# A change to a kernel

A Trainium2 kernel in raw Bass. Each change is traced through the code before it is run; then its result is given, and at the end why.

## The inputs

From the reference program:

~~~python
D_MODEL = 2048
BATCH = 1
SEQ = 512
DEPTH = 1
CTX_LEN = 256
GRID_W = 64
N_DIR = 2
D_MIX = D_MODEL
SSD_WIDTH = D_MIX // 2
GDN_WIDTH = D_MIX - SSD_WIDTH
SSD_HEAD_DIM = 64
SSD_HEADS = SSD_WIDTH // SSD_HEAD_DIM
SSD_GROUPS = 2
SSD_HEADS_PER_GROUP = SSD_HEADS // SSD_GROUPS
SSD_STATE = 128
SSD_CONV_DIM = SSD_WIDTH + 2 * SSD_GROUPS * SSD_STATE
GDN_HEAD_DIM = 128
GDN_HEADS = GDN_WIDTH // GDN_HEAD_DIM
GDN_CONV_DIM = 3 * GDN_WIDTH
CONV_K = 5
CHUNK = 128
EPS = 1e-6
OFF_XBC = D_MIX
OFF_DT = OFF_XBC + SSD_CONV_DIM
OFF_QKV = OFF_DT + N_DIR * SSD_HEADS
OFF_BETA = OFF_QKV + GDN_CONV_DIM
OFF_ALPHA = OFF_BETA + N_DIR * GDN_HEADS
IN_DIM = OFF_ALPHA + N_DIR * GDN_HEADS
DEPTH_2 = 2
N_MEM = 256
W_MEM = D_MODEL // 4
W_CONV = (D_MODEL - W_MEM) // 2
W_DIFF = D_MODEL - W_MEM - W_CONV
W_MIX = W_CONV + W_DIFF + W_MEM
CONV_GROUP_DIM = 128
CONV_GROUPS = W_CONV // CONV_GROUP_DIM
CONV_WIDTH = 3
DIFF_V_DIM = 128
DIFF_HALF_DIM = 64
MEM_HEAD_DIM = 128
def setup_inputs(seed=0):
    out = dict(first_inputs(seed))
    for name, value in second_inputs(seed + 1).items():
        if name != "x":
            out[name + "_2"] = value
    return out
def setup_inputs(seed=0):
    import zlib
    import numpy as np
    out = dict(_drawn_inputs(seed))
    spreads = {}
    factors = {'c_ctx': 3.634,
     'b_ada': 3.205,
     'conv_ssd_b': 5.177,
     'ssd_d': 3.224,
     'ssd_norm_w': 2.763,
     'gdn_norm_w': 4.775,
     'conv_b_2': 6.095,
     'diff_q_norm_g_2': 7.679,
     'diff_k_norm_g_2': 8.0,
     'lambda_k2_2': 5.373,
     'diff_head_norm_g_2': 7.5,
     'mem_norm_g_2': 8.0,
     'mem_q_norm_g_2': 8.0,
     'mem_k_norm_g_2': 8.0}
    for name, (base, spread) in spreads.items():
        noise = np.random.default_rng([zlib.crc32(name.encode()), seed]).standard_normal(out[name].shape)
        drawn = base * np.exp(spread * noise) if base else spread * noise
        out[name] = jnp.asarray(drawn.astype(out[name].dtype))
    for name, factor in factors.items():
        out[name] = (out[name] * factor).astype(out[name].dtype)
    return out
~~~

## The kernel

This version passes the check below. Parts that the changes do not touch are left out, as marked.

~~~python
import numpy as np
import concourse.bass as bass
from concourse import mybir
from contextlib import ExitStack
F32 = mybir.dt.float32
F32R = mybir.dt.float32r
BF16 = mybir.dt.bfloat16
ACT = mybir.ActivationFunctionType
ALU = mybir.AluOpType
AX = mybir.AxisListType
P = 128
D = 2048
KT = D // P
LAT, CTX = 512, 256
TOK = LAT + CTX
# ... lines 16 to 18 left out
SSD_W, SSD_H, SSD_P, SSD_N, SSD_G = 1024, 16, 64, 128, 2
GDN_W, GDN_H = 1024, 8
# ... lines 21 to 26 left out
LCH, CCH = LAT // P, CTX // P
NCH = LCH + CCH
SCAN = ([LCH + c for c in range(CCH)] + list(range(LCH)),
        [LCH + c for c in range(CCH)][::-1] + list(range(LCH))[::-1])
BETA0, ALPHA0 = 2 * SSD_H, 2 * SSD_H + 2 * GDN_H
# ... lines 32 to 40 left out
NLEVEL = 7
# ... lines 42 to 97 left out
    def sb(self, name, shape, dt=F32):
        return self.ctx.enter_context(self.nc.sbuf_tensor(f"{self.name}_{name}", shape, dt))
# ... lines 100 to 104 left out
def bc(ap, n, at):
    v = ap.unsqueeze(at)
    shape = list(v.shape)
    shape[at] = n
    return v.to_broadcast(shape)
# ... lines 110 to 114 left out
    for rows in ROWS:
# ... lines 116 to 129 left out
def front(nc, dr, cols, c_lat, ident, x_sb, rs, unit_stage, unit_loaded, obuf, kv_stored):
    UK, UN, DEEP, SLOTS = 2, KT // 2, 6, 4
    NB, NK, LEAD, AHEAD = 2 * D // 512, LAYERS * 2 * W_MEM // 512, 4, 6
# ... lines 133 to 157 left out
        rows = ph.sb("rows", [4, 2, 512])
# ... lines 159 to 163 left out
        turned, mst = ph.pb("turned"), ph.pb("mst")
# ... lines 165 to 305 left out
                def take(b):
                    dve.wait_ge(unit_done, last_of["a", b] + 1)
                    if b >= 2:
                        dve.wait_ge(mod_turned, b - 1)
                    dve.tensor_copy(rows[:, b % 2, :], acc[b % 2][0:4, :]).then_inc(row_ready, 1)
# ... lines 311 to 380 left out
Q_NA, Q_EA, Q_ETOT, Q_DT, Q_DTEND = range(5)
Q_BETA, Q_NEA, Q_BEND = Q_DT, Q_DT, Q_DTEND
NQ = 5
W_UK = 4
W_U = KT // W_UK
W_DEEP, W_LEAD = 5, 3
# ... lines 387 to 394 left out
    for t, (kind, n) in enumerate(W_TILES):
# ... lines 396 to 407 left out
def project_and_scan(nc, dr, cols, c_lat, x, stage, w_loaded, wg, kv_stored, tq, ident):
    UK, DEEP, SLOTS, OB = W_UK, W_DEEP, 4, 3
    GW, HG = SSD_W // SSD_G, SSD_H // SSD_G
    W = NCH * NSMALL
    tile_no = {tile: t for t, tile in enumerate(W_TILES)}
    LEAD = W_LEAD
# ... lines 414 to 482 left out
        lg, a, tot = (area[:, 8 * TOK + n * W:8 * TOK + (n + 1) * W] for n in range(3))
        cum = area[:, 8 * TOK + 3 * W:8 * TOK + 3 * W + 3 * P].rearrange("p (n q) -> p n q", n=3)
        E = area[:, 0:2048].rearrange("p (j d c q) -> p j d c q", j=2, d=2, c=LCH)
# ... lines 486 to 508 left out
        turned, taken, cb_done, cb_taken = ph.sem("turned"), ph.sem("taken"), ph.sem("cb_done"), ph.sem("cb_taken")
# ... lines 510 to 958 left out
                def take(e):
                    kind, n, part = e
                    dve.wait_ge(turned, turn_no[e] + 1)
                    if kind == "y":
                        dve.wait_ge(evacuated, tile_no["z", n] + 1)
                        dve.tensor_tensor(zt[:, n % 4, :], tb[:], zt[:, n % 4, :], ALU.mult).then_inc(taken, 1)
                        return
                    c0, nch = (0, LCH) if part == 0 else (LCH, CCH)
                    dst = b_tok[:, c0:c0 + nch, :] if kind == "b" else x_tok[:, c0:c0 + nch, n % 4 * P:(n % 4 + 1) * P]
                    dve.tensor_copy(dst, tb[:, 0:nch * P].rearrange("p (c e) -> p c e", c=nch)).then_inc(taken, 1)
# ... lines 969 to 1062 left out
def gdn(nc, dr, cols, tq, ident):
    HG = 4
    NG = GDN_H // HG
    GW = HG * P
    LV = NLEVEL - 1
# ... lines 1068 to 1083 stand in the diff
        if i + 1 < NG:
# ... lines 1085 to 1094 stand in the diff
        return divmod(s, NCH)
    def lat_before(s):
        i, t = split_step(s)
        return i * LCH + max(0, t - CCH)
# ... lines 1099 to 1103 left out
    with Phase(nc, "gdn") as ph:
        qT, kT, vT = ph.sb("qT", [P, HG, LAT]), ph.sb("kT", [P, HG, TOK]), ph.sb("vT", [P, HG, TOK])
        zT = ph.sb("zT", [P, HG, LAT])
        sk, sq = ph.sb("sk", [P, HG, LAT]), ph.sb("sq", [P, HG, LAT])
        k_tok, v_tok = ph.sb("k_tok", [P, NCH, GW]), ph.sb("v_tok", [P, NCH, GW])
        kk, kq = ph.sb("kk", [P, NCH, GW]), ph.sb("kq", [P, LCH, GW])
        E = ph.sb("E", [P, 2, HG, NCH, P])
# ... lines 1111 to 1120 stand in the diff
        PT, V, X, Y = ([ph.pb(f"{n}{d}") for d in range(2)] for n in ("PT", "V", "X", "Y"))
        def two(name):
            return [ph.sem(f"{name}{d}") for d in range(2)]
        c_loaded, eps_ready, tt_zeroed = ph.sem("c_loaded"), ph.sem("eps_ready"), ph.sem("tt_zeroed")
# ... lines 1125 to 1128 left out
        kc_root, kl_root, q_root = (ph.sem(n) for n in ("kc_root", "kl_root", "q_root"))
        kc_unit, kl_unit, q_unit = (ph.sem(n) for n in ("kc_unit", "kl_unit", "q_unit"))
        item_done, item_a, item_d = ph.sem("item_done"), ph.sem("item_a"), ph.sem("item_d")
        es_ready, at_ready, a1_ready, tb0_ready, attn_ready = (two(n) for n in ("es_ready", "at_ready", "a1_ready", "tb0_ready", "attn_ready"))
        pm_done, q_ready, t0_ready, upd_done, ev_done = (two(n) for n in ("pm_done", "q_ready", "t0_ready", "upd_done", "ev_done"))
        tb_ready = two("tb_ready")
        ks_done, qs_done, r_ready, y_done, vp_ready, vn_ready = (
            two(n) for n in ("ks_done", "qs_done", "r_ready", "y_done", "vp_ready", "vn_ready"))
        ds_done, av_done, s_ready, oq_done, o_done = (two(n) for n in ("ds_done", "av_done", "s_ready", "oq_done", "o_done"))
        o_zeroed, osq_ready, var_ready, std_ready, o_normed = (ph.sem(n) for n in ("o_zeroed", "osq_ready", "var_ready", "std_ready", "o_normed"))
        stored = ph.sem("stored")
        def per_head(ap):
            return ap.rearrange("p (h e) -> p h e", h=HG)
        def narrow(h):
            return slice(h * HALF, (h + 1) * HALF)
        def narrow_t(h):
            return slice(BW + h * HALF, BW + (h + 1) * HALF)
        def late(d):
            return slice((1 - d) * HALF, (2 - d) * HALF)
        def across(rows):
            return HALVES[1 - HALVES.index(rows)]
        def q_rows(rows, v):
            return across(rows) if v >= 2 else rows
        def new_tt_rows(rows, v):
            return rows if v == LV - 1 else across(rows)
        def early(d):
            return slice(d * HALF, (d + 1) * HALF)
        def block_at(h, part):
            return slice(h * P + part.start, h * P + part.stop)
        def col(q, i, c, d, h, first, n=1):
            at = i * HG + first + d * GDN_H + h
            return tq[:, q, c, at:at + n]
        def wait_taken(eng, e):
            eng.wait_ge(item_d if e[1] in ON_DVE else item_a, taken_no[e])
# ... lines 1163 to 1169 left out
        with nc.Block() as block:
            @block.sync
            def _(sp):
                def rows(src, i, at):
                    return src[at + i * GW:at + (i + 1) * GW, :].rearrange("(k p) t -> p k t", p=P)
                def load_ctx(i):
                    if i:
                        for d in range(2):
                            sp.wait_ge(ks_done[d], 1 + (i - 1) * (NCH - 1))
                        sp.wait_ge(item_done, item_no[i - 1, "kk", 5] + 1)
                        sp.wait_ge(item_done, item_no[i - 1, "k", 5] + 1)
                    sp.dma_start(kT[:, :, LAT:TOK], rows(dr.kvT, i, 0)[:, :, LAT:TOK]).then_inc(kc_loaded, 16)
                    for d in range(2):
                        if i:
                            sp.wait_ge(es_ready[d], (i - 1) * NCH + 2)
                        at = ALPHA0 + d * GDN_H + i * HG
                        sp.dma_start(ctx_part(d), dr.arow[at:at + HG, LAT:TOK].partition_broadcast(P)).then_inc(ec_loaded, 16)
                def load_v(i):
                    if i:
                        sp.wait_ge(item_done, item_no[i - 1, "v", 3] + 1)
                    sp.dma_start(vT[:], rows(dr.kvT, i, GDN_W)).then_inc(v_loaded, 16)
                def load_lat(i):
                    for d in range(2):
                        if i:
                            sp.wait_ge(attn_ready[d], LCH * i)
                            sp.wait_ge(es_ready[d], NCH * i)
                        at = ALPHA0 + d * GDN_H + i * HG
                        sp.dma_start(lat_part(d), dr.arow[at:at + HG, 0:LAT].partition_broadcast(P)).then_inc(el_loaded, 16)
                    if i:
                        for d in range(2):
                            sp.wait_ge(ks_done[d], (NCH - 1) * i)
                        sp.wait_ge(item_done, item_no[i - 1, "kq", 2] + 1)
                    sp.dma_start(kT[:, :, 0:LAT], rows(dr.kvT, i, 0)[:, :, 0:LAT]).then_inc(kl_loaded, 16)
# ... lines 1203 to 1230 left out
            def _(pool):
                for d in range(2):
                    op = pool.memset(TT[:, d], 0.0)
                op.then_inc(tt_zeroed, 1)
                pool.wait_ge(c_loaded, 64)
                def decayed(s):
                    i, t = split_step(s)
                    for d in range(2):
                        c = chunk(s, d)
                        if c >= LCH:
# ... lines 1241 to 1260 stand in the diff
                decayed(0)
                begin(0)
                for s in range(STEPS):
# ... lines 1264 to 1282 stand in the diff
                    i, kind, c = e
                    n = item_no[e]
                    bank = Y[n % 2]
                    if n >= 2:
                        wait_taken(pe, order[n - 2])
# ... lines 1288 to 1307 left out
                    if kind in ("v", "k", "kk", "kq"):
                        for h in range(HG):
                            out, at = bank[:, h * P:(h + 1) * P], slice(c * P, (c + 1) * P)
                            if kind in ("v", "k"):
# ... lines 1312 to 1356 stand in the diff
                        mm = pe.matmul(bank[:, h * P:(h + 1) * P], lhs(h), rhs[:, h * P:(h + 1) * P], start=True, stop=True)
                    mm.then_inc(sem, 1)
                def scan(d, s, part):
# ... lines 1360 to 1362 left out
                    if part == 1 and t:
                        pe.wait_ge(s_ready[d], states_before(s))
                        pe.wait_ge(o_done[d], lat_before(s))
                        heads_product(X[d], lambda h: kT[:, h, at], S[:, d, :], ks_done[d])
                    if part == 2 and lat:
                        pe.wait_ge(r_ready[d], s + 1)
# ... lines 1369 to 1375 stand in the diff
                            pe.wait_ge(o_done[d], lat_before(s))
                        heads_product(X[d], lambda h: TT[:, d, s % 2, h * P:(h + 1) * P], r[:, d, :], y_done[d])
                    if part == 4 and t < NCH - 1:
                        pe.wait_ge(vp_ready[d], states_before(s) + 1)
                        if lat:
                            pe.wait_ge(vn_ready[d], lat_before(s) + 1)
                        wait_taken(pe, (i, "k", c))
                        heads_product(X[d], lambda h: k_tok[:, c, h * P:(h + 1) * P], vp[:, d, :], ds_done[d])
                    if part == 5 and lat:
                        pe.wait_ge(vn_ready[d], lat_before(s) + 1)
# ... lines 1386 to 1417 stand in the diff
            def _(act):
                act.wait_ge(eps_ready, 1)
                def take(e):
# ... lines 1421 to 1423 left out
                    bank = Y[item_no[e] % 2]
                    act.wait_ge(item_done, item_no[e] + 1)
                    if kind in ("v", "k"):
# ... lines 1427 to 1430 left out
                        op = act.activation(item_target(e), bank[:], ACT.Copy)
                    if kind == "cs":
                        op = act.activation(sk[:, 2 * c:2 * c + 2, 0:CTX], bank[:].rearrange("p (h t) -> p h t", h=2), ACT.Ln, bias=eps[:, 1:2])
                    if kind == "ks":
# ... lines 1435 to 1457 stand in the diff
                        act.wait_ge(kl_unit, 2 * i)
                    act.activation(sk[:, :, 0:CTX], kT[:, :, LAT:TOK], ACT.Square).then_inc(kc_squared, 1)
                def root_ctx(i):
                    act.drain()
                    act.activation(sk[:, :, 0:CTX], sk[:, :, 0:CTX], ACT.Exp, scale=-0.5).then_inc(kc_root, 1)
                def decay_ctx(i, d):
                    act.wait_ge(ec_shifted[d], i + 1)
                    act.activation(ctx_part(d), ctx_part(d), ACT.Exp).then_inc(ec_ready[d], 1)
                def decay_lat(i, d, half):
                    act.wait_ge(el_shifted[d], i + 1)
                    part = lat_part(d)[:, PAIRS[half], :]
                    act.activation(part, part, ACT.Exp).then_inc(el_ready[d], 1)
                def square_k(i, half):
                    act.wait_ge(kl_loaded, 16 * (i + 1))
                    act.wait_ge(kc_unit, i + 1)
                    act.activation(sk[:, PAIRS[half], :], kT[:, PAIRS[half], 0:LAT], ACT.Square).then_inc(kl_squared, 1)
                def square_q(i, half):
                    act.wait_ge(q_loaded, 16 * (i + 1))
                    if i:
                        act.wait_ge(q_unit, 2 * i)
                    act.activation(sq[:, PAIRS[half], :], qT[:, PAIRS[half], :], ACT.Square).then_inc(q_squared, 1)
                def root(t, half, sem):
                    act.drain()
                    act.activation(t[:, PAIRS[half], :], t[:, PAIRS[half], :], ACT.Exp, scale=-0.5).then_inc(sem, 1)
                def square_o(i, n, half):
                    for d in range(2):
                        act.wait_ge(o_done[d], LCH * i + (3 if n < 2 else LCH))
                    if i:
                        act.wait_ge(o_normed, LCH * i)
                    for h in range(HG)[PAIRS[half]]:
                        op = act.activation(osq[:], o[:, ENDS[n], h * P:(h + 1) * P], ACT.Square, accum_out=var[:, n * HG + h:n * HG + h + 1])
                        act.drain()
                    op.then_inc(osq_ready, 1)
                def root_o(i, first, last):
                    act.wait_ge(var_ready, i * LCH + last)
# ... lines 1493 to 1547 stand in the diff
                    take(e)
                root_ctx(0)
                for d in range(2):
                    decay_ctx(0, d)
                for e in first_items[2:]:
# ... lines 1553 to 1571 stand in the diff
                            square_o(NG - 1, n, half)
                    root_o(NG - 1, 2 * pair, 2 * pair + 2)
            @block.vector
            def _(dve):
# ... lines 1576 to 1579 left out
                def take(e):
                    i, kind, c = e
                    if kind not in ON_DVE:
# ... lines 1583 to 1588 stand in the diff
                        dve.scalar_tensor_tensor(out=zT[:, c, :], in0=bank[:], scalar=cols[:, COL["gdn_norm_w"]:COL["gdn_norm_w"] + 1],
                                                 in1=zT[:, c, :], op0=ALU.mult, op1=ALU.mult).then_inc(item_d, 1)
                        return
                    if kind == "kq" and i:
                        for d in range(2):
                            dve.wait_ge(attn_ready[d], LCH * i)
                    dve.tensor_copy(item_target(e), bank[:]).then_inc(item_d, 1)
# ... lines 1596 to 1600 left out
                def shift_ctx(i, n):
                    d, h = divmod(n, HG)
                    if n == 0:
                        dve.wait_ge(ec_loaded, 32 * (i + 1))
                    op = shift(i, d, h, range(LCH, NCH))
                    if h == HG - 1:
                        op.then_inc(ec_shifted[d], 1)
                def shift_lat(i, n):
                    d, h = divmod(n, HG)
                    if n == 0:
                        dve.wait_ge(el_loaded, 32 * (i + 1))
                    op = shift(i, d, h, range(LCH))
                    if h == HG - 1:
                        op.then_inc(el_shifted[d], 1)
# ... lines 1615 to 1621 left out
                def unit_q(i, half):
                    dve.wait_ge(q_root, 2 * i + half + 1)
                    part = PAIRS[half]
                    dve.tensor_tensor(qT[:, part, :], qT[:, part, :], sq[:, part, :], ALU.mult).then_inc(q_unit, 1)
                def weighted(s, d, heads):
                    i, t = split_step(s)
                    c = chunk(s, d)
                    if heads[0] == 0:
                        wait_taken(dve, (i, "kk", c))
                        dve.drain()
# ... lines 1632 to 1662 stand in the diff
                    lat = c < LCH
                    tiles = [(h, slice(h * P, (h + 1) * P)) for h in range(HG)]
# ... lines 1665 to 1713 left out
                def normalise(n):
                    c = ENDS[n]
                    dve.tensor_tensor(per_head(o[:, c, :]), per_head(o[:, c, :]), bc(var[:, n * HG:(n + 1) * HG], P, 2), ALU.mult).then_inc(o_normed, 1)
                for n in range(2 * HG):
                    shift_ctx(0, n)
                unit_ctx(0)
                for e in first_items:
# ... lines 1721 to 1769 stand in the diff
                    normalise(first)
                    normalise(first + 1)
                for e in last_items:
# ... lines 1773 to 1783 left out
LEAD_TILES, LEAD_K = 4, 4
# ... lines 1785 to 1793 left out
UK = KT // 2
# ... lines 1795 to 1804 left out
        for j, (t, half) in enumerate(UNITS):
# ... lines 1806 to 1821 left out
def layers(nc, dr, cols, c_lat, ident, rs, x, x_rs):
    NQ_ALL = LAYERS * NU
    NG = D // 512
# ... lines 1825 to 1829 left out
    DEEP, SLOTS, LEAD = 4, 4, 3
# ... lines 1831 to 1840 left out
        for t, (kind, _) in enumerate(TILES):
# ... lines 1842 to 1848 left out
        at = [(7, "mk", 0), (11, "mk", 1)]
# ... lines 1850 to 1855 left out
        for beat, kind, n in sorted(at):
# ... lines 1857 to 1866 left out
        at = [(7, "mv", 0), (8, "mv", 1)]
# ... lines 1868 to 1871 left out
        for beat, kind, n in sorted(at):
# ... lines 1873 to 1887 left out
        qs, ks, vT = four[:, 0, :], four[:, 1, :], four[:, 2, :]
# ... lines 1889 to 1896 left out
        PT = room[:, 5120:6144].rearrange("p (j k q) -> p j k q", j=2, k=LCH)
        sq = room[:, 6144:7168].rearrange("p (j t) -> p j t", j=2)
# ... lines 1899 to 1908 left out
        ones, half = ph.sb("ones", [P, P]), ph.sb("half", [P, P])
# ... lines 1910 to 1925 left out
        rs_ready, mk_ready, q_ready, k_ready, mq_ready = (ph.sem(n) for n in ("rs_ready", "mk_ready", "q_ready", "k_ready", "mq_ready"))
        scored, score_read, max_ready, exp_done, p_ready = (ph.sem(n) for n in ("scored", "score_read", "max_ready", "exp_done", "p_ready"))
        turned, taken, pv_done, y_taken, y_done = (ph.sem(n) for n in ("turned", "taken", "pv_done", "y_taken", "y_done"))
# ... lines 1929 to 2712 left out
def program(nc, dr):
    with Phase(nc, "all") as whole:
        cols = whole.sb("cols", [P, NCOL])
        ident = whole.sb("ident", [P, P])
# ... lines 2717 to 2728 left out
        with Phase(nc, "stream") as ph:
            x, x_rs = ph.sb("x", [P, KT, LAT]), ph.sb("x_rs", [P, LAT])
            layers(nc, dr, cols, c_lat, ident, rs, x, x_rs)
def kernel(**inputs):
# ... lines 2733 to 2739 stand in the diff
        a = np.ascontiguousarray(a)
        arrays[f"in_{name}_dram"] = a
# ... lines 2742 to 2752 left out
~~~

## The check

Each version is built for the chip and then run in the instruction-level simulator with its race detector on. The run must end, and the outputs must be finite and agree with the reference within bounds. A version can fail by a data race, a semaphore race, a deadlock, NaN or inf, wrong values, a read of memory that it has not written, or a refusal by the build. The simulator fills memory that was never written with NaN and refuses most reads of bytes that still belong to an earlier tile.

## Change 1, to the kernel above

~~~diff
--- before.py
+++ after.py
@@ -1068,16 +1068,23 @@
     BW = HG * HALF
     HALVES = (slice(0, HALF), slice(HALF, P))
     STEPS = NG * NCH
-    ITEMS = {(0, 0): [("v", 4), ("v", 5)], (0, 1): [("k", 4), ("k", 5)], (0, 2): [("v", 0), ("v", 1)], (0, 3): [("v", 2), ("v", 3)],
-             (0, 4): [("ks", h) for h in range(4)], (0, 5): [("qs", h) for h in range(4)],
-             (1, 1): [("kk", 0), ("kk", 3)], (1, 2): [("kk", 1), ("kk", 2)],
-             (1, 3): [("k", 0), ("k", 1)], (1, 4): [("k", 2), ("k", 3)],
-             (1, 5): [("kq", 0), ("kq", 3)], (1, 6): [("kq", 1), ("kq", 2)]}
-    EARLY = {(4, 0): [("cs", 0), ("cs", 1)], (4, 4): [("kk", 4)], (4, 5): [("kk", 5)]}
-    FINISH = {(2, 1): [("o", 0), ("o", 1)], (2, 2): [("o", 2), ("o", 3)]}
+    SLOTS = range(1, LV)
+    NS = LV - 1
+    ITEMS = {(0, 1): [("v", 4), ("v", 5)], (0, 2): [("k", 4), ("k", 5)], (0, 3): [("v", 0)],
+             (0, 4): [("ks", 0), ("ks", 1)], (0, 5): [("ks", 2), ("ks", 3)],
+             (1, 1): [("qs", h) for h in range(4)], (1, 2): [("kk", 0), ("kk", 3)], (1, 3): [("kk", 1), ("kk", 2)],
+             (1, 4): [("k", 0), ("k", 3)], (1, 5): [("kq", 0), ("kq", 3)],
+             (2, 1): [("kq", 1), ("kq", 2)], (2, 4): [("v", 3)], (2, 5): [("v", 1), ("v", 2)],
+             (3, 1): [("k", 1)], (3, 2): [("k", 2)]}
+    EARLY = {(4, 1): [("cs", 0), ("cs", 1)], (4, 4): [("kk", 4)], (4, 5): [("kk", 5)]}
+    FINISH = {(2, 2): [("o", 0), ("o", 1)], (2, 3): [("o", 2), ("o", 3)]}
+    SHIFTS = ({(0, 1): (0, 1), (0, 2): (2, 3), (0, 3): (4, 5), (0, 4): (6, 7)},
+              {(0, 1): (2,), (0, 2): (3,), (0, 3): (4, 5), (0, 4): (6,), (0, 5): (7,)})
+    SHIFTS_NEXT = {(5, 4): (0,), (5, 5): (1,)}
+    CTX_SHIFTS = {(2, 4): (0,), (2, 5): (1,), (3, 1): (2,), (3, 2): (3,), (3, 3): (4,), (3, 4): (5,), (3, 5): (6, 7)}
     ENDS = (1, 2, 0, 3)
     PAIRS = (slice(0, 2), slice(2, 4))
-    ON_DVE = ("kk", "kq", "o")
+    ON_DVE = ("kk", "kq", "o", "lg")
     def items_at(s, v):
         i, t = divmod(s, NCH)
         out = [(i,) + e for e in ITEMS.get((t, v), ())]
@@ -1085,10 +1092,15 @@
             out += [(i + 1,) + e for e in EARLY.get((t, v), ())]
         if i:
             out += [(i - 1,) + e for e in FINISH.get((t, v), ())]
+        if s and v == 1:
+            out += [(s - 1, "lg", 0)]
         return out
+    def last_update(s, v):
+        return [(s - 1, "lu", 0)] if s and v == 2 else []
     first_items = [(0,) + e for v in sorted(EARLY) for e in EARLY[v]]
+    last_levels = [(STEPS - 1, "lg", 0), (STEPS - 1, "lu", 0)]
     last_items = [(NG - 1,) + e for v in sorted(FINISH) for e in FINISH[v]]
-    order = first_items + [e for s in range(STEPS) for v in range(NLEVEL) for e in items_at(s, v)] + last_items
+    order = first_items + [e for s in range(STEPS) for v in SLOTS for e in last_update(s, v) + items_at(s, v)] + last_levels + last_items
     item_no = {e: n for n, e in enumerate(order)}
     taken_no = {e: sum((f[1] in ON_DVE) == (e[1] in ON_DVE) for f in order[:n + 1]) for n, e in enumerate(order)}
     def split_step(s):
@@ -1111,10 +1123,12 @@
         neg, strict = ph.sb("neg", [P, 2, P]), ph.sb("strict", [P, 2, P])
         level = ph.sb("level", [P, 2, LV, HALF])
         ones = ph.sb("ones", [P, P])
-        AT = ph.sb("AT", [P, 2, 2, GW])
+        AT = ph.sb("AT", [P, 2, 3, GW])
         TU, Q = ph.sb("TU", [P, 2, 2, 2 * BW]), ph.sb("Q", [P, 2, BW])
+        QL = ph.sb("QL", [P, BW])
         TT = ph.sb("TT", [P, 2, 2, GW])
-        attn, r, vn, vp, S = (ph.sb(n, [P, 2, GW]) for n in ("attn", "r", "vn", "vp", "S"))
+        attn = ph.sb("attn", [P, 2, 2, GW])
+        r, vn, vp, S = (ph.sb(n, [P, 2, GW]) for n in ("r", "vn", "vp", "S"))
         o = ph.sb("o", [P, LCH, GW])
         var, osq = ph.sb("var", [P, LCH * HG]), ph.sb("osq", [P, P])
         eps = ph.sb("eps", [P, 2])
@@ -1241,20 +1255,20 @@
                             pool.wait_ge(ec_ready[d], i + 1)
                         else:
                             pool.wait_ge(el_ready[d], 2 * i + 2)
-                        if s >= 2:
-                            pool.wait_ge(pm_done[d], (s - 1) * NLEVEL)
-                        pool.tensor_tensor(per_head(AT[:, d, s % 2, :]), E[:, d, :, c, :], bc(strict[:, d, :], HG, 1), ALU.mult)\
+                        if s >= 3:
+                            pool.wait_ge(item_done, item_no[s - 3, "lg", 0] + 1)
+                        pool.tensor_tensor(per_head(AT[:, d, s % 3, :]), E[:, d, :, c, :], bc(strict[:, d, :], HG, 1), ALU.mult)\
                             .then_inc(es_ready[d], 1)
                 def begin(s):
                     for d in range(2):
-                        at = per_head(AT[:, d, s % 2, :])
+                        at = per_head(AT[:, d, s % 3, :])
                         pool.wait_ge(at_ready[d], s + 1)
                         pool.tensor_tensor(at, at, bc(ident[:], HG, 1), ALU.add).then_inc(a1_ready[d], 1)
                         pool.drain()
                         if s >= 2:
-                            pool.wait_ge(y_done[d], s - 1)
+                            pool.wait_ge(item_done, item_no[s - 2, "lg", 0] + 1)
                         for rows in HALVES:
-                            op = pool.tensor_tensor(per_head(TU[rows, d, s % 2, BW:2 * BW]), per_head(AT[rows, d, s % 2, :])[:, :, rows],
+                            op = pool.tensor_tensor(per_head(TU[rows, d, s % 2, BW:2 * BW]), per_head(AT[rows, d, s % 3, :])[:, :, rows],
                                                     bc(level[rows, 1 - d, 0, :], HG, 1), ALU.mult)
                         op.then_inc(tb0_ready[d], 1)
                         pool.drain()
@@ -1264,19 +1278,20 @@
                     i, t = split_step(s)
                     if s + 1 < STEPS:
                         decayed(s + 1)
-                    if t == CCH:
-                        if i:
-                            pool.wait_ge(item_done, item_no[i - 1, "o", HG - 1] + 1)
-                        pool.memset(o[:], 0.0).then_inc(o_zeroed, 1)
                     for d in range(2):
                         c = chunk(s, d)
                         if c < LCH:
                             if t == CCH and d == 0:
                                 wait_taken(pool, (i, "kq", 2))
-                            pool.wait_ge(av_done[d], lat_before(s))
-                            pool.tensor_tensor(per_head(attn[:, d, :]), E[:, d, :, c, :], per_head(kq[:, c, :]), ALU.mult).then_inc(attn_ready[d], 1)
+                            if lat_before(s):
+                                pool.wait_ge(av_done[d], lat_before(s) - 1)
+                            pool.tensor_tensor(per_head(attn[:, d, s % 2, :]), E[:, d, :, c, :], per_head(kq[:, c, :]), ALU.mult).then_inc(attn_ready[d], 1)
                     if s + 1 < STEPS:
                         begin(s + 1)
+                    if t == CCH:
+                        if i:
+                            pool.wait_ge(item_done, item_no[i - 1, "o", HG - 1] + 1)
+                        pool.memset(o[:], 0.0).then_inc(o_zeroed, 1)
             @block.tensor
             def _(pe):
                 def item(e):
@@ -1312,45 +1327,49 @@
                                 mm = pe.transpose(out, (vT if kind == "v" else kT)[:, h, at], ident[:])
                             else:
                                 mm = pe.matmul(out, kT[:, h, at], (kT if kind == "kk" else qT)[:, h, at], start=True, stop=True)
+                    if kind == "lg":
+                        for d in range(2):
+                            pe.wait_ge(ev_done[d], (i + 1) * NS)
+                        for h in range(HG):
+                            for d in range(2):
+                                mm = pe.matmul(bank[late(d), narrow(h)], AT[early(d), d, i % 3, block_at(h, late(d))],
+                                               TU[early(d), d, i % 2, narrow(h)], start=True, stop=True)
+                    if kind == "lu":
+                        wait_taken(pe, (i, "lg", 0))
+                        for d in range(2):
+                            pe.wait_ge(tb_ready[d], (i + 1) * NS)
+                        for h in range(HG):
+                            for d in range(2):
+                                mm = pe.matmul(bank[early(d), narrow(h)], QL[late(d), narrow(h)], TT[late(d), d, i % 2, block_at(h, late(d))],
+                                               start=True, stop=True)
                     if kind == "o":
                         for n in range(LCH):
                             mm = pe.transpose(bank[:, n * P:(n + 1) * P], o[:, n, c * P:(c + 1) * P], ident[:])
                     mm.then_inc(item_done, 1)
                 def grow(d, s, v):
-                    if v == 0:
-                        pe.wait_ge(a1_ready[d], s + 1)
-                        pe.wait_ge(q_ready[d], s * LV)
-                    elif v == 1:
+                    if v == 1:
                         pe.wait_ge(t0_ready[d], s + 1)
+                        pe.wait_ge(q_ready[d], s * NS)
                     else:
-                        pe.wait_ge(ev_done[d], s * LV + v - 1)
+                        pe.wait_ge(ev_done[d], s * NS + v - 1)
                     for h in range(HG):
-                        if v == LV:
-                            mm = pe.matmul(PT[d][late(d), narrow(h)], AT[early(d), d, s % 2, block_at(h, late(d))], TU[early(d), d, s % 2, narrow(h)],
+                        for rows in HALVES:
+                            mm = pe.matmul(PT[d][q_rows(rows, v), narrow(h)], AT[rows, d, s % 3, block_at(h, rows)], TU[rows, d, s % 2, narrow(h)],
                                            start=True, stop=True)
-                            continue
-                        for rows in HALVES:
-                            right = ident[rows, rows] if v == 0 else TU[rows, d, s % 2, narrow(h)]
-                            mm = pe.matmul(PT[d][q_rows(rows, v), narrow(h)], AT[rows, d, s % 2, block_at(h, rows)], right, start=True, stop=True)
                     mm.then_inc(pm_done[d], 1)
                 def update(d, s, v):
-                    pe.wait_ge(q_ready[d], s * LV + v)
+                    pe.wait_ge(q_ready[d], s * NS + v)
                     if v == 1:
                         pe.wait_ge(tb0_ready[d], s + 1)
-                    pe.wait_ge(ev_done[d], s * LV + v - 1)
-                    pe.wait_ge(tb_ready[d], s * (LV - 1) + v - 1)
-                    if v == LV:
-                        for h in range(HG):
-                            mm = pe.matmul(V[d][early(d), narrow(h)], Q[late(d), d, narrow(h)], TT[late(d), d, s % 2, block_at(h, late(d))],
-                                           start=True, stop=True)
-                    else:
-                        for h in range(HG):
-                            for rows in HALVES:
-                                q = q_rows(rows, v)
-                                pe.matmul(PT[d][rows, narrow_t(h)], TU[q, d, s % 2, narrow_t(h)], Q[q, d, narrow(h)], start=True, stop=True)
-                            for rows in HALVES:
-                                q = q_rows(rows, v)
-                                mm = pe.matmul(V[d][new_tt_rows(rows, v), narrow(h)], Q[q, d, narrow(h)], TU[q, d, s % 2, narrow_t(h)], start=True, stop=True)
+                    pe.wait_ge(ev_done[d], s * NS + v - 1)
+                    pe.wait_ge(tb_ready[d], s * NS + v - 1)
+                    for h in range(HG):
+                        for rows in HALVES:
+                            q = q_rows(rows, v)
+                            pe.matmul(PT[d][rows, narrow_t(h)], TU[q, d, s % 2, narrow_t(h)], Q[q, d, narrow(h)], start=True, stop=True)
+                        for rows in HALVES:
+                            q = q_rows(rows, v)
+                            mm = pe.matmul(V[d][new_tt_rows(rows, v), narrow(h)], Q[q, d, narrow(h)], TU[q, d, s % 2, narrow_t(h)], start=True, stop=True)
                     mm.then_inc(upd_done[d], 1)
                 def heads_product(bank, lhs, rhs, sem):
                     for h in range(HG):
@@ -1369,7 +1388,7 @@
                         heads_product(X[d], lambda h: qT[:, h, at], S[:, d, :], qs_done[d])
                     if part == 3:
                         pe.wait_ge(r_ready[d], s + 1)
-                        pe.wait_ge(ev_done[d], (s + 1) * LV)
+                        wait_taken(pe, (s, "lu", 0))
                         if lat:
                             pe.wait_ge(oq_done[d], lat_before(s) + 1)
                         if t == 0:
@@ -1386,32 +1405,33 @@
                         pe.wait_ge(attn_ready[d], lat_before(s) + 1)
                         if t < NCH - 1:
                             pe.wait_ge(s_ready[d], states_before(s) + 1)
-                        heads_product(X[d], lambda h: attn[:, d, h * P:(h + 1) * P], vn[:, d, :], av_done[d])
+                        heads_product(X[d], lambda h: attn[:, d, s % 2, h * P:(h + 1) * P], vn[:, d, :], av_done[d])
                 pe.wait_ge(c_loaded, 64)
                 for e in first_items:
                     item(e)
                 for s in range(STEPS):
-                    for v in range(NLEVEL):
-                        with_scan = s and 1 <= v <= 5
+                    for v in SLOTS:
                         grow(0, s, v)
-                        if v:
-                            if v >= 2:
-                                update(1, s, v - 1)
+                        if v >= 2:
+                            update(1, s, v - 1)
                         elif s:
-                            update(1, s - 1, LV)
-                        if with_scan:
+                            update(1, s - 1, NS)
+                        if s:
                             scan(0, s - 1, v)
-                        if v:
-                            update(0, s, v)
+                        for e in last_update(s, v):
+                            item(e)
+                        update(0, s, v)
                         grow(1, s, v)
-                        if with_scan:
+                        if s:
                             scan(1, s - 1, v)
                         for e in items_at(s, v):
                             item(e)
-                update(1, STEPS - 1, LV)
+                update(1, STEPS - 1, NS)
                 for part in range(1, 6):
                     for d in range(2):
                         scan(d, STEPS - 1, part)
+                    for e in last_levels[part - 1:part]:
+                        item(e)
                 for e in last_items:
                     item(e)
             @block.scalar
@@ -1435,23 +1455,20 @@
                         op = act.activation(sk[:, c, :], bank[:], ACT.Ln, bias=eps[:, 1:2])
                     if kind == "qs":
                         op = act.activation(sq[:, c, :], bank[:], ACT.Ln, bias=eps[:, 0:1], scale=float(P))
+                    if kind == "lu":
+                        for d in range(2):
+                            op = act.activation(per_head(TT[early(d), d, i % 2, :])[:, :, late(d)], per_head(bank[early(d), 0:BW]), ACT.Copy)
                     op.then_inc(item_a, 1)
                 def evacuate(d, s, v):
-                    act.wait_ge(upd_done[d], s * LV + v)
-                    if v < LV - 1:
-                        act.activation(TU[:, d, s % 2, 0:BW], PT[d][:, BW:2 * BW], ACT.Copy).then_inc(ev_done[d], 1)
+                    act.wait_ge(upd_done[d], s * NS + v)
+                    act.activation(TU[:, d, s % 2, 0:BW], PT[d][:, BW:2 * BW], ACT.Copy).then_inc(ev_done[d], 1)
+                    if v < NS:
                         act.activation(TU[:, d, s % 2, BW:2 * BW], V[d][:, 0:BW], ACT.Copy).then_inc(tb_ready[d], 1)
                         return
-                    elif v < LV:
-                        act.wait_ge(tt_zeroed, 1)
-                        act.activation(TU[:, d, s % 2, 0:BW], PT[d][:, BW:2 * BW], ACT.Copy).then_inc(ev_done[d], 1)
-                        for rows in HALVES:
-                            op = act.activation(per_head(TT[rows, d, s % 2, :])[:, :, rows], per_head(V[d][rows, 0:BW]), ACT.Copy)
-                        op.then_inc(tb_ready[d], 1)
-                        return
-                    else:
-                        op = act.activation(per_head(TT[early(d), d, s % 2, :])[:, :, late(d)], per_head(V[d][early(d), 0:BW]), ACT.Copy)
-                    op.then_inc(ev_done[d], 1)
+                    act.wait_ge(tt_zeroed, 1)
+                    for rows in HALVES:
+                        op = act.activation(per_head(TT[rows, d, s % 2, :])[:, :, rows], per_head(V[d][rows, 0:BW]), ACT.Copy)
+                    op.then_inc(tb_ready[d], 1)
                 def square_ctx(i):
                     act.wait_ge(kc_loaded, 16 * (i + 1))
                     if i:
@@ -1493,55 +1510,43 @@
                     part = var[:, first * HG:last * HG]
                     act.activation(part, part, ACT.Sqrt).then_inc(std_ready, last - first)
                 def at_middle(i, t, v):
-                    if i and (t, v) == (0, 1):
-                        square_o(i - 1, 0, 0)
-                    if i and (t, v) == (0, 2):
-                        square_o(i - 1, 1, 0)
-                    if (t, v) == (0, 4):
-                        square_k(i, 1)
-                    if (t, v) == (0, 5):
-                        square_q(i, 0)
-                    if (t, v) == (0, 6):
-                        root(sk, 0, kl_root)
-                    if (t, v) == (1, 0):
-                        decay_lat(i, 0, 0)
-                    if (t, v) == (1, 2):
-                        decay_lat(i, 1, 1)
-                    if (t, v) == (1, 3):
-                        root(sq, 1, q_root)
-                    if i and (t, v) == (1, 4):
-                        square_o(i - 1, 2, 1)
-                    if i and (t, v) == (1, 5):
-                        square_o(i - 1, 3, 1)
-                    if i + 1 < NG and (t, v) == (4, 1):
-                        root_ctx(i + 1)
-                    if i + 1 < NG and t == 4 and v in (4, 5):
-                        decay_ctx(i + 1, v - 4)
-                def before_items(i, t, v):
-                    if (t, v) == (0, 5):
-                        square_q(i, 1)
-                def at_end(i, t, v):
-                    if i and (t, v) == (0, 1):
-                        square_o(i - 1, 0, 1)
-                    if i and (t, v) == (0, 2):
-                        square_o(i - 1, 1, 1)
+                    if i and t == 0 and v in (1, 2):
+                        square_o(i - 1, v - 1, 0)
                     if (t, v) == (0, 3):
                         square_k(i, 0)
-                    if (t, v) == (0, 6):
-                        root(sk, 1, kl_root)
-                    if (t, v) == (1, 0):
-                        decay_lat(i, 0, 1)
+                    if (t, v) == (0, 4):
+                        square_q(i, 0)
+                    if t == 0 and v in (4, 5):
+                        decay_lat(i, 0, v - 4)
+                    if (t, v) == (0, 5):
+                        root(sk, 0, kl_root)
                     if (t, v) == (1, 1):
                         decay_lat(i, 1, 0)
+                        decay_lat(i, 1, 1)
                     if (t, v) == (1, 2):
                         root(sq, 0, q_root)
-                    if i and (t, v) == (1, 3):
-                        square_o(i - 1, 2, 0)
-                    if i and (t, v) == (1, 4):
-                        square_o(i - 1, 3, 0)
+                    if i and t == 1 and v in (3, 4):
+                        square_o(i - 1, v - 1, 0)
+                    if i + 1 < NG and (t, v) == (4, 2):
+                        root_ctx(i + 1)
+                    if i + 1 < NG and t == 4 and v in (3, 4):
+                        decay_ctx(i + 1, v - 3)
+                def at_end(i, t, v):
+                    if i and t == 0 and v in (1, 2):
+                        square_o(i - 1, v - 1, 1)
+                    if (t, v) == (0, 3):
+                        square_k(i, 1)
+                    if (t, v) == (0, 4):
+                        square_q(i, 1)
+                    if (t, v) == (0, 5):
+                        root(sk, 1, kl_root)
+                    if (t, v) == (1, 2):
+                        root(sq, 1, q_root)
+                    if i and t == 1 and v in (3, 4):
+                        square_o(i - 1, v - 1, 1)
                     if i and (t, v) == (1, 5):
                         root_o(i - 1, 0, LCH)
-                    if i + 1 < NG and (t, v) == (3, 6):
+                    if i + 1 < NG and (t, v) == (3, 5):
                         square_ctx(i + 1)
                 square_ctx(0)
                 for e in first_items[0:2]:
@@ -1553,19 +1558,21 @@
                     take(e)
                 for s in range(STEPS):
                     i, t = split_step(s)
-                    for v in range(NLEVEL):
+                    for v in SLOTS:
                         if v >= 2:
                             evacuate(1, s, v - 1)
-                        elif v == 0 and s:
-                            evacuate(1, s - 1, LV)
+                        elif s:
+                            evacuate(1, s - 1, NS)
+                        for e in last_update(s, v):
+                            take(e)
                         at_middle(i, t, v)
-                        if v:
-                            evacuate(0, s, v)
-                        before_items(i, t, v)
+                        evacuate(0, s, v)
                         for e in items_at(s, v):
                             take(e)
                         at_end(i, t, v)
-                evacuate(1, STEPS - 1, LV)
+                evacuate(1, STEPS - 1, NS)
+                for e in last_levels:
+                    take(e)
                 for pair in range(2):
                     for n in (2 * pair, 2 * pair + 1):
                         for half in range(2):
@@ -1583,6 +1590,9 @@
                         return
                     bank = Y[item_no[e] % 2]
                     dve.wait_ge(item_done, item_no[e] + 1)
+                    if kind == "lg":
+                        dve.tensor_scalar(QL[:], bank[:, 0:BW], -1.0, None, ALU.mult).then_inc(item_d, 1)
+                        return
                     if kind == "o":
                         if c == 0:
                             dve.wait_ge(z_loaded, 16 * (i + 1))
@@ -1632,31 +1642,28 @@
                         dve.wait_ge(es_ready[d], s + 1)
                     for h in heads:
                         at = slice(h * P, (h + 1) * P)
-                        op = dve.scalar_tensor_tensor(out=AT[:, d, s % 2, at], in0=AT[:, d, s % 2, at], scalar=col(Q_BETA, i, c, d, h, BETA0),
+                        op = dve.scalar_tensor_tensor(out=AT[:, d, s % 3, at], in0=AT[:, d, s % 3, at], scalar=col(Q_BETA, i, c, d, h, BETA0),
                                                       in1=kk[:, c, at], op0=ALU.mult, op1=ALU.mult)
                     if heads[-1] == HG - 1:
                         op.then_inc(at_ready[d], 1)
+                def turned(d, s):
+                    dve.wait_ge(tb0_ready[d], s + 1)
+                    dve.transpose(TU[:, d, s % 2, 0:BW], TU[:, d, s % 2, BW:2 * BW]).then_inc(t0_ready[d], 1)
                 def weighted_at(s, t, v):
                     if t == 1:
-                        if v == 3:
-                            weighted(s, 0, range(HG))
-                        if v in (4, 5):
-                            weighted(s, 1, range(HG)[PAIRS[v - 4]])
-                    elif 2 <= v <= 5:
-                        d, half = divmod(v - 2, 2)
+                        if v in (3, 4):
+                            weighted(s, v - 3, range(HG))
+                    elif v < NS:
+                        d, half = divmod(v - 1, 2)
                         weighted(s, d, range(HG)[PAIRS[half]])
+                    if v == NS:
+                        for d in range(2):
+                            turned(d, s)
                 def masked(d, s, v):
-                    dve.wait_ge(pm_done[d], s * NLEVEL + v + 1)
-                    if v == 0:
-                        dve.tensor_tensor(per_head(TU[:, d, s % 2, 0:BW]), per_head(PT[d][:, 0:BW]), bc(level[:, d, 0, :], HG, 1), ALU.mult)\
-                            .then_inc(t0_ready[d], 1)
-                        return
+                    dve.wait_ge(pm_done[d], s * NS + v)
                     if v == 1 and s:
-                        dve.wait_ge(upd_done[d], s * LV)
-                    if v < LV:
-                        dve.tensor_tensor(per_head(Q[:, d, :]), per_head(PT[d][:, 0:BW]), bc(level[:, d, v, :], HG, 1), ALU.mult).then_inc(q_ready[d], 1)
-                    else:
-                        dve.tensor_scalar(Q[late(d), d, :], PT[d][late(d), 0:BW], -1.0, None, ALU.mult).then_inc(q_ready[d], 1)
+                        dve.wait_ge(upd_done[d], s * NS)
+                    dve.tensor_tensor(per_head(Q[:, d, :]), per_head(PT[d][:, 0:BW]), bc(level[:, d, v, :], HG, 1), ALU.mult).then_inc(q_ready[d], 1)
                 def scan(d, s, part):
                     i, t = split_step(s)
                     c = chunk(s, d)
@@ -1721,49 +1728,48 @@
                     take(e)
                 for d in range(2):
                     weighted(0, d, range(HG))
+                for d in range(2):
+                    turned(d, 0)
                 for s in range(STEPS):
                     i, t = split_step(s)
-                    for v in range(NLEVEL):
-                        with_scan = s and 1 <= v <= 5
+                    for v in SLOTS:
                         masked(0, s, v)
-                        if with_scan:
+                        if s:
                             scan(0, s - 1, v)
                         masked(1, s, v)
-                        if with_scan:
+                        if s:
                             scan(1, s - 1, v)
                         for e in items_at(s, v):
                             take(e)
                         if s + 1 < STEPS:
                             weighted_at(s + 1, t, v)
-                        if t == 0 and v >= 4:
-                            shift_lat(i, 2 * (v - 4))
-                            shift_lat(i, 2 * (v - 4) + 1)
-                        if (t, v) == (0, 6):
+                        for n in SHIFTS[min(i, 1)].get((t, v), ()):
+                            shift_lat(i, n)
+                        if i + 1 < NG:
+                            for n in SHIFTS_NEXT.get((t, v), ()):
+                                shift_lat(i + 1, n)
+                        if (t, v) == (0, 5):
                             unit_k(i, 0)
-                        if (t, v) == (1, 0):
+                        if (t, v) == (1, 1):
                             unit_k(i, 1)
-                            shift_lat(i, 6)
-                            shift_lat(i, 7)
                         if t == 1 and v in (3, 4):
                             unit_q(i, v - 3)
                         if i and (t, v) == (1, 5):
                             variance(i - 1, 0, LCH)
-                        if i and (t, v) == (1, 6):
+                        if i and (t, v) == (2, 1):
                             reciprocals(i - 1, 0, LCH)
-                            normalise(0)
-                            normalise(1)
-                        if i and (t, v) == (2, 0):
-                            normalise(2)
-                            normalise(3)
-                        if i + 1 < NG and t == 3:
-                            shift_ctx(i + 1, v)
-                        if i + 1 < NG and (t, v) == (4, 0):
-                            shift_ctx(i + 1, 7)
+                            for n in range(LCH):
+                                normalise(n)
+                        if i + 1 < NG:
+                            for n in CTX_SHIFTS.get((t, v), ()):
+                                shift_ctx(i + 1, n)
                         if i + 1 < NG and (t, v) == (4, 3):
                             unit_ctx(i + 1)
                 for part in range(1, 6):
                     for d in range(2):
                         scan(d, STEPS - 1, part)
+                    for e in last_levels[part - 1:part]:
+                        take(e)
                 for first in (0, 2):
                     variance(NG - 1, first, first + 2)
                     reciprocals(NG - 1, first, first + 2)
@@ -2733,7 +2739,7 @@
     import types as _types
     import concourse.bacc as _bacc
     from concourse.bass_utils import run_bass_kernel_spmd as _run
-    nc = _bacc.Bacc("TRN2", target_bir_lowering=False, num_devices=1)
+    nc = _bacc.Bacc("TRN2", target_bir_lowering=False, num_devices=1, dynamic_dma_scratch_size=8192)
     arrays, dr = {}, {}
     laid_out = {name: inputs[name] for name in INPUTS} | front_inputs(inputs)
     for name, a in laid_out.items():
~~~

### Trace

1. Hunks in order.
   - Schedule: `SLOTS` is 1..5, `NS` is 5, the `ITEMS`, `EARLY` and `FINISH` tables move, and "lg" and "lu" become items in `order`.
   - Buffers: `AT` goes to 3 slots, `attn` to 2, and `QL` is new.
   - Pool: `decayed` and `begin` wait on "lg" items, the `attn` wait is loosened, and the memset of `o` moves after `begin`.
   - PE: level 0 of `grow` goes. The last level becomes "lg" and "lu" through the `Y` banks. `grow` and `update` count by `NS`.
   - ACT: "lu" writes `TT`, and `evacuate` always copies from `PT`. `at_middle` and `at_end` are rearranged.
   - DVE: "lg" writes `QL`, `turned` transposes `TU`, and the shifts are rescheduled.
   - Builder: `dynamic_dma_scratch_size=8192`.

2. Does the blockwise transpose replace level 0? `dve.transpose(TU[:, d, s % 2, 0:BW], TU[:, d, s % 2, BW:2 * BW])` works on 32×32 blocks, as the Trainium skill's VectorE page states. The source places `AT[rows]...[:, :, rows]` masked by `level[..., 0, :]`, so row p of a half meets column p of that half. If level 0 pairs neighbouring rows, as the first of seven doublings from 1 to 128, each pair lies in a diagonal 32-block and other blocks hold zeros. The lines that build `level` are left out. Nothing printed contradicts the result.

3. Three slots of `AT`: `decayed(3)` overwrites slot 0 after `item_no[0, "lg", 0] + 1`. Item lg(0) is issued at step 1, slot 1, after every `grow` of step 0, and it is the last reader of that slot. For s=11, lg(8) is issued in step 9, while pool asks for it in its step-10 pass. Closed without a cycle.

4. `TU` slot s%2: `begin(s)` waits for lg(s-2), which itself waits `ev_done` for (s-1)*5 on both directions. Thus the matmul readers and the ACT writers are finished, and `turned` follows through `tb0_ready`.

5. `QL` and `TT`: lg fills rows 64:128 for d=0 and 0:64 for d=1, so `bank[:, 0:BW]` is fully written before the DVE read. lu waits `wait_taken(pe, (i, "lg", 0))`. A later lg is behind lu on PE, and MATMULs complete in order. Scan part 3 waits `wait_taken(pe, (s, "lu", 0))`, one slot after lu is issued. The tail issues lg after part 1 and lu after part 2, in time for part 3.

6. Can the shifts hang? With i=1, `shift_lat(1, 0)` sits at step 5, slot 4, and waits for 64 on `el_loaded`. The loads need `attn_ready` 4 and `es_ready` 6. Pool's step-5 attn needs `av_done` 2, met by part 5 of s=3 in step 4. `decayed(6)` needs `ec_ready` 2 from ACT at (4,3) and (4,4). No cycle shows, though the sync call order (lines 1203 to 1230) is left out.

7. Which load overwrites an operand of a moved item? `load_v(1)` waits only `item_done, item_no[i - 1, "v", 3] + 1` and then writes all of `vT`. Formerly v 3 was the last v item, at (0,3). Now v 3 stands at (2,4), and `(2, 5): [..., ("v", 1), ("v", 2)]` follow it. Those two transposes read `vT[:, h, at]` after the value that releases the load. `load_v` therefore no longer covers its readers. An earlier wait on the sync queue could hide this only if `load_v(1)` is called behind a later event such as `ks_done` of `load_lat(1)`. The calls are not printed, so this stands as a strong suspicion.

8. The `kT` counterpart: items k 1 and k 2 move to (3,1) and (3,2), past kq 2 at (2,1). `load_lat(1)` also waits `ks_done[d]` ≥ 5, raised by s=5 in step 6. PE completes matmuls in order, so those reads are over.

9. PSUM at the step boundary. At step s-1, slot 5, `update(0, s-1, 5)` writes both `PT[0]` upper columns and `V[0]`. ACT then runs `act.activation(TU[:, d, s % 2, 0:BW], PT[d][:, BW:2 * BW], ACT.Copy)`, which now exists for the last level too. On PE the next use of `PT[0]` is `grow(0, s, 1)`, writing `PT[0]` columns 0:BW. What holds it back?

10. The v==1 branch waits `t0_ready[d], s + 1` and `q_ready[d], s * NS`. The second is `masked(0, s-1, 5)`, which precedes the update. The first is `turned(0, s)`, after `tb0_ready`; on DVE it stands behind `masked(0, s-1, 5)`, and so reaches `ev_done[0]` of step s-1 only up to level 4. Neither carries `ev_done[0]` = s*5.

11. Does another path order them? At s=1, PE between `update(0,0,5)` and `grow(0,1,1)` runs `grow(1,0,5)`, which waits `ev_done[1]` 4, and the items ks 2 and ks 3. ACT's `evacuate(1,0,4)` comes before `evacuate(0,0,5)`. The items wait for `order[n - 2]`, namely ks 0 and ks 1, taken in slot 4. On DVE, `masked(1,0,5)` needs that same `grow(1,0,5)`, and `unit_k(0,0)` comes after `turned`'s place in neither chain: it stands later than `turned`. So nothing includes the completion of `evacuate(0,0,5)`.

12. The other direction: `update(1, s-1, NS)` is followed by scan(0,s-1,1), `update(0,s,1)` and `grow(1,s,1)`. `update(0,s,1)` awaits `ev_done[0]`, not `ev_done[1]`; lg, which awaits both, is issued afterwards. The ACT read of `PT[1]` is likewise unordered against that write.

13. Columns differ, 256:512 against 0:256, but both access all four quadrants of one 2 KiB bank. The Trainium skill's PSUM page says a TensorE write and a ScalarE read on one bank and quadrant collide even at disjoint columns, with no arbitration. In the old code the last level wrote only `V`, and its PT reads were covered by `ev_done` through `pm_done`. The removed last-level branch took that cover with it. `masked(0, s, 1)` on DVE may meet the same ACT read.

14. Remaining places. `attn[s % 2]` is overwritten after `av_done` of two lat steps earlier, which matches two slots. The `o` memset waits for item "o" 3 at (2,3), and `begin` no longer stands behind it. `AT`, `attn` and `QL` grow 4+4+1 KiB per partition against an explicit 8 KiB scratch; the total cannot be formed.

15. Weighing: the unordered access to bank `PT[d]` at each step boundary follows wholly from printed lines and first arises when step 1 begins. The `vT` overwrite in step 2 comes later and depends on unseen call order. Both are of the same kind. No cycle or wrong arithmetic was found. The forecast is a race, foremost the PSUM bank conflict between `evacuate(d, s-1, 5)` and `grow(d, s, 1)`.

Verdict before the run: it fails with a data race (chance of passing: 13 in 100).

### Result

The version failed with a data race.

~~~text
PsumBankConflict: PSUM bank conflict (core 0): Activation READ(gdn_PT0) and the earlier PE WRITE(gdn_PT0) both use PSUM bank 0, partitions 0-31, and nothing orders them: the earlier instruction is PE instruction #5510 and engine Activation is only synchronized with PE instructions through #5493.
Prior Instruction I-11190 :  PE Matmult out=[dt.float32@gdn_PT0_set+192:[[512, 64], [1, 64]]] in=[dt.float32@gdn_TU_set+704:[[2048, 64], [1, 64]], dt.float32@gdn_AT_set+896:[[3072, 64], [1, 64]]] start_tensor_calc=True stop_tensor_calc=True tile_size=(64, 64) tile_position=(0, 0) 
Current Instruction I-15595 : ACT Activation wait:S[gdn_upd_done0]>=5 out=[dt.float32@gdn_TU_set:[[2048, 128], [1, 256]]] in=[dt.float32@gdn_PT0_set+256:[[512, 128], [1, 256]], 0, 1, 0] func=ActivationFunctionType.Copy  update:S[gdn_ev_done0]++1
~~~

## Trying a fix

Steps 9 to 13 found it. I-11190 is `grow(0, 1, 1)`, head 3: AT+896 and TU+704 lie in slot 1. I-15595 is `evacuate(0, 0, 5)`, waiting for upd_done0 at 5. `grow` must await `ev_done`; step 7's `vT` slip is mended too.

~~~diff
--- before.py
+++ after.py
@@ -1201,5 +1201,5 @@
                 def load_v(i):
                     if i:
-                        sp.wait_ge(item_done, item_no[i - 1, "v", 3] + 1)
+                        sp.wait_ge(item_done, item_no[i - 1, "v", 2] + 1)
                     sp.dma_start(vT[:], rows(dr.kvT, i, GDN_W)).then_inc(v_loaded, 16)
                 def load_lat(i):
@@ -1351,4 +1351,5 @@
                         pe.wait_ge(t0_ready[d], s + 1)
                         pe.wait_ge(q_ready[d], s * NS)
+                        pe.wait_ge(ev_done[d], s * NS)
                     else:
                         pe.wait_ge(ev_done[d], s * NS + v - 1)
~~~

`ev_done[d]` at s * 5 puts the whole PT read before `grow(d, s, 1)` and so before `masked(d, s, 1)`. For d=1, `update(1, s-1, 5)` precedes that wait on PE, so no cycle arises. The new `vT` wait is met at (2,5). It would deadlock only if `load_v(1)` preceded `load_ctx(1)`, which `shift_ctx(1, 0)` needs at (2,4); the likely order is the reverse. Left-out waits of other loads remain a risk, so passing is likely, not sure. Chance of passing: 77 in 100.

The patched version passed the check.

The pass confirms that ordering `grow(d, s, 1)` after the last `ev_done[d]` closes the conflict (the patched version was not run on a chip). This cures it; in exchange `grow(d, s, 1)`, and all that PE issues behind it, waits for the copy. The later release of `load_v(1)` caused no deadlock, but was not run alone. The forecast's "only if `load_v(1)` preceded `load_ctx(1)`" guesses at left-out calls. The check reported nothing else.

## Why change 1 failed

The deciding rule is the bank rule of the Trainium skill's PSUM page: two engines on one bank and quadrant must be ordered, whatever the columns.

In the kernel before the change the last copy from `PT` was level 5. `grow` at level 6 waited `ev_done` for it, and `masked`'s `q_ready` carried that to the next step's `grow`.

That page measured errors and wrong data for such a write and read, so overlap on a chip could bring both (not run).

The trace in hindsight. Steps 9 to 11 decided it, and step 13 supplied the bank rule. One clause of step 13 needs correcting: in the old code `update` at the last level wrote `V` alone, while `grow` at `v == LV` wrote `PT[d][late(d), narrow(h)]`, and both of them waited for the `ev_done` of level 5. The step's conclusion, that the removed branch took the cover with it, stands.

The result confirms the `d=0` pair. The `d=1` pair of step 12 and the DVE read of step 13 were not reported; the added wait covers both, DVE through `pm_done`.

Step 7's second fault is likely, though it rests on left-out calls and no run reported it. The patched version waits for `("v", 2)`, the last v item, so it does not depend on an earlier wait. Step 2 also leans on unprinted `level` lines. The pass shows that steps 2 and 6 hid no failure in the simulator.

To carry over. When a pipelined loop loses its last stage and the new last stage reads a PSUM bank on another engine, check that the next trip's first matmul into a quadrant of that bank which the read covers waits for that read, even at disjoint columns.
